# A change to a kernel

A Trainium2 kernel in Tile. Each change is traced through the code before it is run; then its result is given, and at the end why.

## The inputs

From the reference program:

~~~python
D_MODEL = 1024
BATCH = 1
SEQ = 256
DEPTH = 1
D_CONV = D_MODEL // 2
D_POOL = D_MODEL // 2
D_SC = D_MODEL // 2
CONV_A_K = 31
SC_K = 3
POOL_WINDOWS = (2, 4, 8, 16)
N_POOL_GROUPS = len(POOL_WINDOWS)
POOL_GROUP_DIM = D_POOL // N_POOL_GROUPS
POOL_OUT_DIM = D_MODEL // N_POOL_GROUPS
MAX_WINDOW = max(POOL_WINDOWS)
N_BRANCH = 3
PROJ_SPLITS = (D_CONV, 2 * D_CONV, 2 * D_CONV + D_POOL, 2 * D_CONV + D_POOL + D_SC,
               2 * D_CONV + D_POOL + 2 * D_SC, 2 * D_CONV + D_POOL + 3 * D_SC)
D_IN_PROJ = 2 * D_CONV + D_POOL + 3 * D_SC + N_BRANCH * D_MODEL
N_MEM = 256
XATTN_HEADS = 4
XATTN_HEAD_DIM = D_MODEL // XATTN_HEADS
MOE_GROUPS = 4
EXPERTS_PER_GROUP = 4
N_EXPERTS = MOE_GROUPS * EXPERTS_PER_GROUP
EXPERT_TOP_K = 2
D_EXPERT = D_MODEL // 4
EPS = 1e-6
GRID_W = 64
ATT_HEADS = 8
ATT_KV_HEADS = 2
ATT_HEAD_DIM = 64
ATT_Q_DIM = ATT_HEADS * ATT_HEAD_DIM
ATT_KV_DIM = ATT_KV_HEADS * ATT_HEAD_DIM
ATT_BLOCK = 128
ROPE_THETA = 10000.0
X_HEADS = 4
def setup_inputs(seed=0):
    out = dict(first_inputs(seed))
    for name, value in second_inputs(seed + 1).items():
        if name != "x":
            out[name + "_2"] = value
    return out
def setup_inputs(seed=0):
    import zlib
    import numpy as np
    out = dict(_drawn_inputs(seed))
    spreads = {}
    factors = {'pool_scale': 3.448,
     'norm_x_g': 8.0,
     'norm_mem_g': 3.503,
     'b_rg': 28.109,
     'b_re': 22.265,
     'q_norm_g_2': 8.0,
     'k_norm_g_2': 6.54,
     'conv_b_2': 3.912,
     'hg_lb_2': 2.778,
     'hg_out_norm_g_2': 3.006}
    for name, (base, spread) in spreads.items():
        noise = np.random.default_rng([zlib.crc32(name.encode()), seed]).standard_normal(out[name].shape)
        drawn = base * np.exp(spread * noise) if base else spread * noise
        out[name] = jnp.asarray(drawn.astype(out[name].dtype))
    for name, factor in factors.items():
        out[name] = (out[name] * factor).astype(out[name].dtype)
    return out
~~~

## The kernel

This version passes the check below. Parts that the changes do not touch are left out, as marked.

~~~python
import copy
from contextlib import ExitStack, contextmanager
import numpy as np
import concourse.bacc as bacc
import concourse.bass as bass
import concourse.tile as tile
from concourse import mybir
from concourse.bass_utils import run_bass_kernel_spmd
F32 = mybir.dt.float32
F32R = mybir.dt.float32r
U8 = mybir.dt.uint8
AF = mybir.ActivationFunctionType
# ... lines 13 to 15 left out
P = 128
T = 256
D = 1024
EPS = 1e-6
PE = ("pe", None)
# ... lines 21 to 25 left out
def weight_plan():
# ... lines 27 to 32 left out
    def both(name, groups, turn, rows=np.arange(1024)):
        for t in range(0, 8, turn):
            for cols in groups:
                for k in range(t, t + turn, 2):
# ... lines 37 to 94 left out
VOFF = {}
# ... lines 96 to 100 left out
class Act:
    def __init__(self, hi, lo, nk):
        self.hi, self.lo, self.nk = hi, lo, nk
# ... lines 104 to 120 left out
        self.pe, self.on, self.done, self.busy = False, None, False, False
# ... lines 122 to 129 left out
class Clock:
    LAG = 0.13
    def __init__(self):
        self.free = {"pe": 0.0, "dve": 0.0, "act": 0.0, "dma": 1.7}
        self.log, self.last, self.func = {}, 0.0, None
    @staticmethod
    def span(ap):
        row = ap.ap[0][0]
        lo = ap.offset % row
        return ap.tensor.name, lo, lo + sum(s * (n - 1) for s, n in ap.ap[1:]) + 1
    def when(self, reads, writes=(), eng=None):
        t = 0.0
        for aps, every in ((reads, False), (writes, True)):
            for ap in aps:
                name, lo, hi = self.span(ap)
                for e in self.log.get(name, ()):
                    if (every or e[3]) and e[0] < hi and lo < e[1] and not e[4] == eng == "pe":
                        t = max(t, e[2] + (self.LAG + (0.12 if eng == "pe" else 0.0) if e[4] else 0.0))
        return t
    def issue(self, eng, cost, reads, writes, lag=0.0):
        end = max(self.free[eng], self.when(reads, writes, eng)) + cost
        self.free[eng] = end
        end += lag
        for ap in writes:
            name, lo, hi = self.span(ap)
            l = [e for e in self.log.get(name, ()) if not (lo <= e[0] and e[1] <= hi)]
            l.append([lo, hi, end, True, eng])
            self.log[name] = l
        for ap in reads:
            name, lo, hi = self.span(ap)
            l = self.log.setdefault(name, [])
            for e in l:
                if not e[3] and e[4] == eng and e[0] == lo and e[1] == hi:
                    e[2] = max(e[2], end)
                    break
            else:
                l.append([lo, hi, end, False, eng])
# ... lines 167 to 184 left out
                cost = 0.069 + n / 960.0 * (6.7 if name == "reciprocal" else 1.0)
                if name in ("scalar_tensor_tensor", "tensor_scalar") and any(size(x) == 1 for x in reads) and n > 1:
                    cost += 0.06
            else:
                cost = 0.093 + n / 1200.0
                f = next((x for x in args if isinstance(x, AF)), AF.Copy)
                if f not in self.BASE and f != c.func:
                    cost += 1.28
                    c.func = f
            c.issue(self.key, cost, reads, writes)
            return fn(out, *args, **kw)
        return call
class Net:
# ... lines 198 to 204 stand in the diff
        self.dbg = dbg or {}
        self.c = Clock()
        self.V = Engine(self.c, tc.nc.vector, "dve")
        self.S = Engine(self.c, tc.nc.scalar, "act")
        self.rings = {}
        pool = lambda name, bufs, **kw: ctx.enter_context(tc.tile_pool(name=name, bufs=bufs, **kw))
        self.cpool = pool("const", 1)
        self.stg = pool("stg", self.STG)
        self.wsp = pool("wsp", 4)
        self.big = pool("big", 8)
        self.sml = pool("sml", 3)
        self.ps = pool("ps", 8, space=PSUM)
# ... lines 217 to 221 left out
        self.live, self.held = [], {}
        self.pieces, off = [], 0
        for name, _, rows, cols in PLAN:
# ... lines 225 to 231 left out
    def name(self, s):
        self.uid += 1
        return f"{s}{self.uid}"
    def tile(self, pool, shape, dt, tag, bufs):
        t = pool.tile(shape, dt, tag=tag, name=self.name(tag), bufs=bufs)
        name, ring = t.tensor.name, self.rings.setdefault((id(pool), tag), [])
        if len(ring) >= bufs:
            busy = self.busy() if tag == "b" else {x.tensor.name for x in self.kept.get(tag, {}).values()}
            old = min([x for x in ring if x not in busy] or ring, key=self.c.used)
            self.c.born(name, self.c.used(old))
            ring.remove(old)
        ring.append(name)
        return t
    @contextmanager
    def phase(self, name, **tags):
        with self.tc.tile_pool(name=name, bufs=1) as p:
            old, self.ph = getattr(self, "ph", None), (p, tags)
            yield
            self.ph = old
    def t4(self, dt=F32):
        p, tags = self.ph
# ... lines 253 to 255 left out
    def pad(self, w):
        p, tags = self.ph
        t = self.tile(p, [P, 4 * tags["padw"]], F32, "pad", tags["pad"])
        return t[:, :4 * w].rearrange("p (a t) -> p a t", a=4)
    def t8(self, dt=F32):
        return self.tile(self.big, [P, 8, T], dt, "t8", 8)
    def t1(self, w=256):
        return self.tile(self.sml, [P, 256], F32, "t1", 4)[:, :w]
    def t2(self, tag="t2", bufs=2, pool=None):
        return self.tile(pool or self.sml, [P, 2, T], F32, tag, bufs)
    def col(self, w, tag="col", bufs=8):
        return self.tile(self.sml, [P, 16 if tag == "col" else 8], F32, tag, bufs)[:, :w]
    def row(self, tag, bufs=1, pool=None):
        return self.tile(pool or self.sml, [P, T], F32, tag, bufs)
    def vec(self, name, i, n=1):
        o, _ = VOFF[name]
        return self.vecs[:, o + i:o + i + n]
    @staticmethod
    def bc(r, n):
        return r[:, None, :].to_broadcast([P, n, T])
# ... lines 276 to 278 left out
    def spawn(self, gen, prio):
        t = Task(gen, prio, self.now)
        self.tasks.append(t)
        self.tasks.sort(key=lambda x: x.prio)
        return t
# ... lines 284 to 295 left out
        at = t.at()
# ... lines 297 to 301 left out
    def wait(*ts):
        yield None, lambda: max(t.ready for t in ts) if all(t.done for t in ts) else None
    def splits(self, urgent):
        c, f = self.c, self.c.free
        for n, eng, lim, tag in ((self.n_lo, "dve", self.LO - 1, ("wlo", self.LO)),
# ... lines 307 to 312 left out
            at = max(c.when([src] + ([self.whi[n]] if eng == "dve" else [])), self.room(*tag))
# ... lines 314 to 323 left out
    def room(self, tag, bufs):
        ring = self.rings.get((id(self.wsp), tag), [])
        kept = {x.tensor.name for x in self.kept[tag].values()}
        return 0.0 if len(ring) < bufs else min((self.c.used(x) for x in ring if x not in kept), default=0.0)
    def split_weight(self, eng, n, src):
        w = src.shape[1]
        if eng == "act":
            hi = self.tile(self.wsp, [P, 1024], F32R, "whi", self.HI)[:, :w]
            self.S.copy(hi, src)
            self.whi[n] = hi
            self.n_hi += 1
        else:
            lo = self.tile(self.wsp, [P, 1024], F32R, "wlo", self.LO)[:, :w]
            self.V.tensor_sub(lo, src, self.whi[n])
            self.wlo[n] = lo
# ... lines 339 to 346 left out
    def cost(self, n):
        name, nk, nc, _ = self.pieces[n]
        return nk * nc / 1024 * (1.3 if name.startswith("w_e") else 2.7)
    def load(self, most=1 << 30):
        while self.n_dma < min(len(self.pieces), most):
            _, nk, nc, off = self.pieces[self.n_dma]
# ... lines 353 to 364 left out
    def lend(self, n):
        self.lending = True
        for _ in range(n):
            t = self.t8().rearrange("p a t -> p (a t)")
# ... lines 369 to 375 left out
        at = c.when([], [out])
# ... lines 377 to 392 left out
    def need(self, t, until=None):
# ... lines 394 to 413 left out
    def drain(self, *ts):
        for t in ts:
            self.need(t)
    def bank(self, n=1):
        def free():
            if len(self.live) + n > self.banks:
                return None
            ring, busy = self.rings.get((id(self.ps), "b"), []), self.busy()
            idle = sorted(self.c.used(x) for x in ring if x not in busy)
            k = n - 1 - (8 - len(ring))
            return 0.0 if k < 0 else idle[k] if k < len(idle) else None
        yield "pe", free
        bs = [self.bank_tile() for _ in range(n)]
        return bs[0] if n == 1 else bs
    def acquire(self, tag, n, most):
        yield None, lambda: 0.0 if self.held.get(tag, 0) + n <= most else None
        self.held[tag] = self.held.get(tag, 0) + n
# ... lines 431 to 441 left out
    def unbank(self, *bs):
        for b in bs:
            self.live.remove(b.tensor.name)
    def gtile(self):
        self.banks = self.BANKS
        room = lambda: len(self.busy()) <= 6
        while not room():
            self.need(next((g[1] for g in self.groups if g[1] is not None), self.tasks[0]), room)
        self.gowner.append(None)
        return Group(self.gbanks(2))
    def gbanks(self, n):
        self.groups.append([[], None])
        bs = []
        for _ in range(n):
# ... lines 456 to 458 left out
    def evac(self, gen, act=None, ks=(), prio=0):
        t = self.spawn(gen, prio)
# ... lines 461 to 466 left out
    def take(self, name):
        nm, nk, ncol, _ = self.pieces[self.used]
# ... lines 469 to 472 left out
        hi, lo = self.whi.pop(self.used), self.wlo.pop(self.used)
        self.used += 1
        return [(hi[:, k * ncol:(k + 1) * ncol], lo[:, k * ncol:(k + 1) * ncol]) for k in range(nk)]
# ... lines 476 to 479 left out
        at = self.c.when(aps, out)
        while at > self.now + 0.1 and self.advance():
            pass
    def mm(self, out, lhsT, rhs, start, stop):
        n = size(rhs)
        slow = rhs.dtype == F32
        self.c.issue("pe", max(0.107 if slow else 0.027, 0.0022 + n * (4 if slow else 1) / 2400.0), [lhsT, rhs], [out])
        self.nc.tensor.matmul(out, lhsT, rhs, start=start, stop=stop, skip_group_check=True)
    def transpose(self, out, in_, ident):
        self.c.issue("pe", 0.213, [in_], [out])
        self.nc.tensor.transpose(out, in_, ident)
    def lin(self, name, act, npc=4, nm=4):
        ps = self.gtile()
        nk, k = sum(self.pieces[self.used + i][1] for i in range(npc)), 0
        for _ in range(npc):
            for whi, wlo in self.take(name):
                self.block(act, k)
                self.settle((whi, wlo, act.hi[:, k], act.lo[:, k]), ps.flat)
                for m in range(nm):
                    ms = slice(m * P, (m + 1) * P)
                    self.mm(ps[:, m], whi[:, ms], act.hi[:, k], k == 0 and m % 2 == 0, False)
                    self.mm(ps[:, m], whi[:, ms], act.lo[:, k], False, False)
# ... lines 502 to 505 left out
    def lin_both(self, name, act, turn):
        pss = [self.gtile() for _ in range(2)]
        for t in range(0, 8, turn):
            for ps in pss:
                for k in range(t, t + turn, 2):
                    for i, (whi, wlo) in enumerate(self.take(name)):
                        self.block(act, k + i)
                        self.settle((whi, wlo, act.hi[:, k + i], act.lo[:, k + i]), ps.flat)
# ... lines 514 to 524 left out
        for _ in range(npc):
# ... lines 526 to 544 left out
        return Act(*[self.tile(p, [P, 2, T], F32R, "ea", 6) for _ in range(2)], nk)
# ... lines 546 to 563 left out
        self.S.activation(s, ms, AF.Abs_reciprocal_sqrt, bias=self.eps if eps is None else eps)
# ... lines 565 to 567 left out
        self.V.scalar_tensor_tensor(a, ms, eps, seed, op0=ALU.add, op1=ALU.mult)
        self.V.scalar_tensor_tensor(a, a, -0.5, seed, op0=ALU.mult, op1=ALU.mult)
        self.V.scalar_tensor_tensor(out, a, 1.5, seed, op0=ALU.add, op1=ALU.mult)
# ... lines 571 to 598 left out
    def rms(self, tiles, r, rc=None):
# ... lines 600 to 614 left out
    def memory(self, mem, gname, act, r=None, rc=None):
        m, st = self.t8(), self.Sum(self, "macc")
# ... lines 617 to 631 left out
    def k_proj(self, name, act, g, kT, rt, r):
        ps = self.lin(name, act)
        def ev():
            yield from self.wait(rt)
# ... lines 636 to 639 left out
    def v_proj(self, name, act, g, v, rt, rc):
        ps = self.lin_tok(name, act)
        def ev():
            yield from self.wait(rt)
# ... lines 644 to 649 left out
        self.V.tensor_reduce(nb, ps, axis=AX.X, op=ALU.max)
# ... lines 651 to 661 left out
    def scales(self, rt, rc, by):
        sc = [self.col(2, "scl", 4) for _ in range(2)]
        def gen():
            yield from self.wait(rt)
# ... lines 666 to 679 left out
    def xhead(self, h, q, kT, v, out, deps, vdep, sc):
        yield from self.wait(*deps)
# ... lines 682 to 703 left out
        self.unbank(b)
    def xattn(self, name, act, rt, rc, kT, v, kdep, vdep, fill):
        out = self.new_act()
        self.warm(AF.Exp)
        sct, sc = self.scales(rt, rc, 1.0 / 16)
        def ev(q, ps):
            for s in self.PAIRS:
                self.S.copy(q[:, s], ps[:, s])
                yield
        for g in range(2):
# ... lines 714 to 716 left out
            for h in (2 * g, 2 * g + 1):
                t = self.spawn(self.xhead(h, q, kT, v, out, (qd, kdep[g], sct), vdep, sc), 1)
# ... lines 719 to 721 left out
    def consts(self):
# ... lines 723 to 743 left out
        self.ident = c[:, 0:128]
# ... lines 745 to 751 left out
    def warm_up(self):
        b = self.bank_tile()
        for _ in range(self.WARM):
            self.mm(b[:, :P], self.ones1024, self.ones1024, True, True)
        self.unbank(b)
# ... lines 757 to 760 left out
    def late_consts(self):
# ... lines 762 to 765 left out
        m32 = self.t8().rearrange("p a t -> p (a t)")[:, :7 * P].rearrange("p (l t) -> p l t", l=7)
        self.dma(nc.sync, m32, a["masks"])
        nc.gpsimd.tensor_copy(self.masks, m32)
    def router_gain(self):
        yield None, lambda: self.c.when([self.wr32])
        for k in range(8):
            self.V.tensor_scalar(self.wr[:, k], self.wr32[:, k], self.vec("norm_ffn_g", k), None, op0=ALU.mult)
# ... lines 773 to 777 left out
    def mixer(self, raw, rt, r, act, keys, values):
        V, S = self.V, self.S
# ... lines 780 to 782 left out
        def a_ev(g, ps):
            yield from self.wait(rt)
# ... lines 785 to 797 left out
        conv = self.spawn(self.conv_a(apad, a_done, aact), 5)
# ... lines 799 to 802 left out
        def c_ev(g, ps):
            s = self.t2("ev", 2)
            S.copy(s, ps[:, 0:2])
# ... lines 806 to 812 left out
        def conv_c():
            for b in range(4):
                yield from self.wait(*c_done[:b // 2 + 1])
# ... lines 816 to 818 left out
                for j in (1, 2):
                    V.scalar_tensor_tensor(cc[:, b], cpad[:, b, j:j + T], wj(j), cc[:, b],
                                           op0=ALU.mult, op1=ALU.add)
                yield
        cconv = self.spawn(conv_c(), 1)
        cact = self.new_act(4)
        ps = self.lin(w, act)
        def cb_ev(ps):
            yield from self.wait(cconv)
            for g, s in enumerate(self.PAIRS):
# ... lines 829 to 832 left out
        def gates(n=2):
# ... lines 834 to 838 left out
            for _ in range(n):
# ... lines 840 to 844 left out
        merged = [self.v4() for _ in range(2)]
        mdep = [None, None]
        def c_out(g, ps):
            yield from self.wait(g2[g][1])
# ... lines 849 to 854 left out
        bands = self.t8().rearrange("p a t -> p (a t)")[:, :1536].rearrange("p (b t) -> p b t", b=4)
        self.dma(self.nc.sync, bands, self.a["bands"])
        ps = self.lin_tok(w, act)
        u = self.ph[0].tile([P, 2, 512], F32, name="u")
        def u_ev(ps):
            for i in range(2):
                S.copy(u[:, i], ps[i])
# ... lines 862 to 864 left out
        def pool_task():
            yield from self.wait(ud)
            for g in range(2):
                b = yield from self.bank()
# ... lines 869 to 875 left out
                self.unbank(b)
                yield
        pt = self.spawn(pool_task(), 1)
        g1 = gates()
        self.need(pt)
        def p_out(g, ps, dep):
            yield from self.wait(g1[g][1], dep)
            for s in self.PAIRS:
                t = self.t2()
                for i in range(2):
                    m = s.start + i
                    V.scalar_tensor_tensor(t[:, i], ps[:, m], self.vec("pool_scale", 4 * g + m),
                                           g1[g][0][:, m], op0=ALU.mult, op1=ALU.mult)
# ... lines 889 to 891 left out
        for g in range(2):
            ps = self.gtile()
            (whi, wlo), = self.take("w_pool_grp")
            for m in range(4):
                ms, k = slice(m * P, (m + 1) * P), 2 * g + m // 2
                self.mm(ps[:, m], whi[:, ms], pact.hi[:, k], m % 2 == 0, False)
                self.mm(ps[:, m], whi[:, ms], pact.lo[:, k], False, False)
# ... lines 899 to 905 left out
        def a_out(g, ps):
            yield from self.wait(g0[g][1], mdep[g])
            ts = [self.t2("ev", 2) for _ in self.PAIRS]
# ... lines 909 to 911 left out
            for j, (t, s) in enumerate(zip(ts, self.PAIRS)):
# ... lines 913 to 915 left out
            for j, t in enumerate(ts):
# ... lines 917 to 920 left out
        self.drain(*[t for t in mact.dep[4:5]])
        return mact
    def conv_a(self, apad, done, aact):
        V, S = self.V, self.S
        acc = self.v4()
        for g in range(2):
            yield from self.wait(done[g])
# ... lines 928 to 932 left out
            for j in range(1, 31):
                for b in bs:
                    V.scalar_tensor_tensor(acc[:, b], apad[:, b, j:j + T], w(b, j), acc[:, b],
                                           op0=ALU.mult, op1=ALU.add)
# ... lines 937 to 939 left out
        b = yield from self.bank()
# ... lines 941 to 946 left out
        st = self.Sum(self, "macc")
        for s in self.PAIRS:
            st.add(acc[:, s])
        yield PE
        self.mean_bc(var, st.acc, self.ones512)
# ... lines 952 to 954 left out
        self.unbank(b)
        yield
        for i in range(4):
            V.scalar_tensor_tensor(acc[:, i], acc[:, i], self.vec("ln_a_g", i), rl, op0=ALU.mult, op1=ALU.mult)
            S.activation(acc[:, i], acc[:, i], AF.Silu, bias=self.vec("ln_a_b", i))
            yield
        for g, s in enumerate(self.PAIRS):
            self.split(aact, 2 * g, 2, acc[:, s])
            yield
    def residual(self, name, act, gname, turn=0):
        nxt = self.new_act() if gname else None
        st = self.Sum(self)
        ts = []
        def ev(g, ps):
# ... lines 969 to 976 left out
            for j in range(2):
                k = 4 * g + 2 * j
                st.add(self.x[:, k:k + 2])
                yield
        both = self.lin_both(name, act, turn) if turn else None
        for g in range(2):
            ps = next(both) if turn else self.lin(name, act)
            ts.append(self.evac(ev(g, ps), nxt, range(4 * g, 4 * g + 4)))
        return nxt, st, ts
    def rms_task(self, st, after, r, rc=None, prio=0):
        def gen():
            if after is not None:
                yield from self.wait(after)
                self.warm(AF.Abs_reciprocal_sqrt)
            yield from self.rms(st.tiles, r, rc)
        return self.spawn(gen(), prio)
    def pc(self, w):
        return self.col(2 * w, "rt", 24).rearrange("p (i e) -> p i e", i=2)
    def first_max(self, src):
        V = self.V
        b4 = lambda t: t.to_broadcast([P, 2, 4])
        mx, oh, im = self.pc(1), self.pc(4), self.pc(1)
        V.tensor_reduce(mx, src, axis=AX.X, op=ALU.max)
        V.tensor_tensor(oh, src, b4(mx), op=ALU.is_ge)
        V.tensor_mul(oh, oh, self.idx4[:, None, :].to_broadcast([P, 2, 4]))
        V.tensor_reduce(im, oh, axis=AX.X, op=ALU.max)
        V.tensor_tensor(oh, oh, b4(im), op=ALU.is_equal)
        return mx, oh
    def route(self, rc, sel):
        V, S = self.V, self.S
        bank = yield from self.bank()
        lg = bank[:, 0:40].rearrange("p (i e) -> p i e", i=2)
# ... lines 1009 to 1014 stand in the diff
        for i in range(2):
            V.scalar_tensor_tensor(l[:, i], lg[:, i], rc[:, i:i + 1], self.br, op0=ALU.mult, op1=ALU.add)
        mg, ohg = self.first_max(l[:, :, 0:4])
        yield PE
        rkp = bank[:, 64:72].rearrange("p (i g) -> p i g", i=2)
        cnt = bank[:, 72:76]
        self.mm(rkp[:, 0], self.tri, ohg[:, 0], False, True)
        self.mm(rkp[:, 1], self.ones, ohg[:, 0], False, False)
        self.mm(rkp[:, 1], self.tri, ohg[:, 1], False, True)
        for i in range(2):
            self.mm(cnt, self.ones, ohg[:, i], False, i == 1)
        eg, sg = self.pc(4), self.pc(1)
# ... lines 1027 to 1030 left out
        for i in range(2):
            V.tensor_mul(pr[:, i], le[:, i], ohg[:, i, :, None].to_broadcast([P, 4, 4]))
# ... lines 1033 to 1041 left out
        V.tensor_reduce(rk, rm, axis=AX.X, op=ALU.add)
        for g in range(4):
            for i in range(2):
                V.tensor_scalar(sel[:, i, g], self.iota, rk[:, i], ohg[:, i, g:g + 1],
                                op0=ALU.is_equal, op1=ALU.mult)
# ... lines 1047 to 1049 left out
        V.tensor_reduce(cm[:, 0], cnt, axis=AX.X, op=ALU.max)
        V.tensor_copy(self.most, cm[:, 0])
        self.unbank(bank)
        V.tensor_reduce(sg, eg, axis=AX.X, op=ALU.add)
        l2 = self.pc(4)
        V.scalar_tensor_tensor(l2, oh1, -3.0e38, ls, op0=ALU.mult, op1=ALU.add)
        _, oh2 = self.first_max(l2)
        V.tensor_add(oh1, oh1, oh2)
        V.tensor_mul(ex, ex, oh1)
        V.tensor_reduce(s2, ex, axis=AX.X, op=ALU.add)
        V.tensor_mul(s2, s2, sg)
        V.reciprocal(s2, s2)
        sv = self.col(16).rearrange("p (i e) -> p i e", i=2)
# ... lines 1063 to 1074 stand in the diff
        self.V.scalar_tensor_tensor(s, h[:, T:2 * T], sc[:, 1 + e:2 + e], s, op0=ALU.mult, op1=ALU.mult)
        yield PE
        for j in range(2):
            self.transpose(h[:, j * P:(j + 1) * P], s[:, j * P:(j + 1) * P], self.ident)
        yield
# ... lines 1080 to 1087 stand in the diff
            self.mm(h, xh[:, k], wlo, False, False)
            self.mm(h, xl[:, k], whi, False, k == nk - 1)
            k += 1
        return k
    def down_mm(self, y, ea, k, whi, wlo, first, last):
        for half in range(2):
            o, cs = y[half], slice(half * 512, (half + 1) * 512)
# ... lines 1095 to 1101 stand in the diff
        past = p.tile([P, 2, 1], F32, name="past")
# ... lines 1103 to 1112 stand in the diff
            V.tensor_sub(lo, s, hi)
            return hi, lo
        for g in range(4):
            sel = p.tile([P, 2, P], F32R, tag="osel", name=self.name("osel"))
            selT = p.tile([P, T], F32R, tag="oselT", name=self.name("oselT"))
            for i in range(2):
                V.tensor_scalar(sel[:, i], self.iota, past[:, i], ohg[:, i, g:g + 1], op0=ALU.is_equal, op1=ALU.mult)
            b = bank()
# ... lines 1121 to 1129 stand in the diff
                self.gather_split(xg[:, 0, k], xg[:, 1, k], b, k)
            y = gt().flat
            for e in range(4):
                h, k = bank(), 0
                ups, downs = loads[4 * g + e]
                for n in ups:
# ... lines 1136 to 1148 stand in the diff
                V.tensor_sub(yt[:, 1, cs], y[half], yt[:, 0, cs])
            for half in range(2):
                o = gt()
                for m in range(4):
                    for c in range(2):
                        d = (4 * half + m) * P
                        self.mm(o[:, m], yt[:, c, d:d + P], selT, c == 0 and m % 2 == 0, c == 1)
                for s in self.PAIRS:
                    k = slice(4 * half + s.start, 4 * half + s.stop)
                    V.tensor_add(self.x[:, k], self.x[:, k], o[:, s])
    def gather(self, out, xh, xl, sel, k):
        for n, (xp, i) in enumerate([(xp, i) for i in range(2) for xp in (xh, xl)]):
            self.mm(out, xp[:, i, k * P:(k + 1) * P], sel[:, i], n == 0, n == 3)
    def gather_split(self, hi, lo, ps, k):
        g = self.vec("norm_ffn_g", k)
        self.S.activation(hi, ps, AF.Copy, scale=g)
        self.V.scalar_tensor_tensor(lo, ps, g, hi, op0=ALU.mult, op1=ALU.subtract)
    def moe(self, st, xdone, fill):
        V, S = self.V, self.S
        p = self.ph[0]
        rc = self.col(2, "rc", 2)
        rt = self.rms_task(st, xdone[1], None, rc)
        xh, xl = [self.t8(F32R).rearrange("p a t -> p (a t)").rearrange("p (i d) -> p i d", i=2) for _ in range(2)]
        sel = p.tile([P, 2, 4, P], F32R, name="sel")
        sc = p.tile([P, 4, 8], F32, name="sc")
        self.most = p.tile([P, 1], mybir.dt.int32, name="most")
        def xtok():
            for half in range(2):
                yield from self.wait(xdone[half])
                for i in range(2):
                    b = yield from self.bank()
                    for j in range(4):
                        self.transpose(b[:, j * P:(j + 1) * P], self.x[:, half * 4 + j, i * P:(i + 1) * P], self.ident)
                    yield
                    cs = slice(half * 512, half * 512 + 512)
                    S.copy(xh[:, i, cs], b)
                    V.tensor_sub(xl[:, i, cs], b, xh[:, i, cs])
                    self.unbank(b)
                    yield
        def routing():
# ... lines 1189 to 1197 stand in the diff
        loads = [(of("w_e_gu", e), of("w_e_down", e)) for e in range(16)]
# ... lines 1199 to 1243 stand in the diff
            gs = slice(g * P, (g + 1) * P)
            (h,), k = self.gbanks(1), 0
            for _ in range(4):
                for wb in self.take("w_e_gu"):
                    self.settle(wb + (xgh[:, k, gs], xgl[:, k, gs]), [h])
                    k = self.up_mm(h, xgh[:, :, gs], xgl[:, :, gs], [wb], k)
                    self.run()
            ea = self.new_ea()
            t = self.groups[-1][1] = self.spawn(self.expert_hidden(h, sc[:, g], e % 4, ea), 0)
            return ea, t
        def combine(g, y, after):
            yt = self.t8(F32R).rearrange("p a t -> p (a t)").rearrange("p (c d) -> p c d", c=2)
            for j in range(2):
                cs = slice(j * 512, j * 512 + 512)
                S.copy(yt[:, 0, cs], y[j])
                V.tensor_sub(yt[:, 1, cs], y[j], yt[:, 0, cs])
                yield
            for m in range(8):
                if m % 4 == 0:
                    yield "pe", lambda: 0.0 if after is None else after.ready if after.done else None
                for c in range(2):
                    self.mm(dn[m // 2][:, m % 2], yt[:, c, m * P:(m + 1) * P], selT[:, g],
# ... lines 1266 to 1268 left out
        for e in range(16):
            (ea, t), nxt = nxt, hidden(e + 1) if e < 15 else None
            if e == self.BACK:
# ... lines 1272 to 1277 left out
            for k in range(2):
                (whi, wlo), = self.take("w_e_down")
                self.settle((whi, wlo, ea[0][:, k], ea[1][:, k]), y)
                self.down_mm(y, ea, k, whi, wlo, e % 4 == 0 and k == 0, e % 4 == 3 and k == 1)
                self.run()
            if e % 4 == 3:
                last = own[1] = self.spawn(combine(e // 4, y, last), 0)
# ... lines 1285 to 1287 left out
    def block1(self):
        x = self.x
        self.dma(self.nc.sync, self.vecs, self.a["vecs"])
        for i, (k, n) in enumerate(((0, 2), (2, 2), (4, 4))):
# ... lines 1292 to 1294 left out
        raw, act, st, r = self.new_act(), self.new_act(), self.Sum(self), self.row("r", 2)
        def parts():
            for k in range(0, 8, 2):
# ... lines 1298 to 1300 left out
                st.add(x[:, k:k + 2])
                yield
        def start():
            yield from self.wait(rt)
            late = None
            for k in range(0, 8, 2):
                h = self.t2()
                for i in range(2):
                    self.V.scalar_tensor_tensor(h[:, i], x[:, k + i], self.vec("norm_mix_g", k + i), r,
                                                op0=ALU.mult, op1=ALU.mult)
# ... lines 1311 to 1316 left out
        pt = self.spawn(parts(), 1)
        raw.dep = [pt] * 8
        rt = self.rms_task(st, pt, r, None, 1)
        act.dep = [self.spawn(start(), 1)] * 8
        rm, rmc = self.row("rm"), self.col(2, "rmc", 1)
        vd, kd, mt, tl = [], [], [], []
        def keys(load):
# ... lines 1324 to 1328 left out
            self.spawn(self.router_gain(), 9)
            tl.extend((self.t8(), self.t8().rearrange("p a t -> p (a t)").rearrange("p (i d) -> p i d", i=2)))
# ... lines 1331 to 1336 left out
        act, st, xd = self.residual("w_o", mact, "norm_x_g", 4)
        rc = self.col(2, "rc", 2)
        rt = self.rms_task(st, xd[1], None, rc)
        self.show("x1", x)
        with self.phase("xattn", t4=2):
            o = self.xattn("w_xq", act, rt, rc, tl[1], tl[2], kd, vd, values)
            self.drain(*o.dep)
# ... lines 1344 to 1346 left out
        _, st, xd = self.residual("w_xo", o, None)
        self.show("x2", x)
        self.kT2 = self.t8()
        def fill2():
            self.kd2 = [self.k_proj("w_xkv_2", mem2, g, self.kT2, self.mt2[1], self.rm2) for g in range(2)]
        with self.phase("moe"):
            dn = self.moe(st, xd, fill2)
        return dn
    def between(self, dn):
        V, x = self.V, self.x
# ... lines 1357 to 1359 left out
        st, sg = self.Sum(self), self.Sum(self, "macc")
        r, rc, rf = self.row("r", 2), self.col(2, "rc", 2), self.row("rl")
        def first():
# ... lines 1363 to 1369 left out
            for j in range(4):
                k = 2 * j
                st.add(x[:, k:k + 2])
# ... lines 1373 to 1375 left out
            b, c = bs = yield from self.bank(2)
            self.mean_bc(b[:, :T], st.acc, self.ones1024)
            self.mean_bc(c[:, :T], sg.acc, self.ones1024)
            yield
            def mix(o, w):
                m = self.small(w)
                V.tensor_scalar(m, b[:, o:o + w], EPS, None, op0=ALU.mult)
# ... lines 1383 to 1385 left out
            self.mean_col(b[:, T:T + 2], st.acc)
# ... lines 1387 to 1391 left out
        def second():
            yield from self.wait(t)
# ... lines 1394 to 1397 left out
            self.unbank(*bs)
        def scale():
            yield from self.wait(t2)
            for k in range(8):
                V.scalar_tensor_tensor(x[:, k], x[:, k], self.vec("norm_f_g", k), rf, op0=ALU.mult, op1=ALU.mult)
                yield
        t = self.spawn(first(), 0)
        t2 = self.spawn(second(), 1)
        act.dep = [t] * 8
        self.xt = self.spawn(scale(), 8)
        return act, t, t2, r, rc
    def mixer2(self, act, rt, rct, r, rc):
        V, S = self.V, self.S
# ... lines 1411 to 1416 left out
        def bounds():
# ... lines 1418 to 1424 left out
            V.tensor_scalar(lbm, lb, -1.0, 1.0, op0=ALU.mult, op1=ALU.add)
            yield
        bt = self.spawn(bounds(), 3)
        p = self.ph[0]
        w = "w_in_2"
        f, kk, qq = [self.t8().rearrange("p (d a) t -> p d a t", d=2) for _ in range(3)]
# ... lines 1431 to 1434 left out
        def f_ev(d, ps):
            yield from self.wait(rt, bt)
# ... lines 1437 to 1440 left out
            for b in range(4):
                V.tensor_scalar(f[:, d, b], f[:, d, b], lbm[:, d, b:b + 1], lb[:, d, b:b + 1],
                                op0=ALU.mult, op1=ALU.add)
# ... lines 1444 to 1452 left out
        def a_ev(ps):
            for s in self.PAIRS:
                S.copy(qa[:, s], ps[:, s])
# ... lines 1456 to 1460 left out
        def k_ev(ps):
            yield from self.wait(rt)
# ... lines 1463 to 1467 left out
        heads = self.spawn(self.gqa(qa, ka, vt, deps, sqs, rct, rc), 2)
        deps["f"] = [self.evac(f_ev(d, self.lin(w, act))) for d in range(2)]
        deps["q"] = self.evac(mul_r(q, self.lin(w, act), AF.Silu))
        deps["hg"] = hg = self.spawn(self.hgrn(f, kk, qq, q, vt, sg, deps), 1)
        def v_ev(g, ps):
            yield from self.wait(rct)
# ... lines 1474 to 1478 left out
        def g_ev(ps):
            yield from self.wait(deps["k"])
# ... lines 1481 to 1498 left out
    def gqa(self, qa, ka, vt, deps, sqs, rt, rc):
        V, S = self.V, self.S
        rq, rk = self.v4(), self.row("rk", 1, self.ph[0])[:, None]
        self.pairs, self.mact = [], None
        def pair(b):
            yield from self.acquire("prob", 2, 4)
            bs = yield from self.bank(2)
            sc = [x.rearrange("p (a t) -> p a t", a=2) for x in bs]
            probs = []
            for j in range(2):
                rows = slice(64 * j, 64 * j + 64)
                for i in range(2):
                    self.mm(sc[j][:, i], rq[rows, b, i * P:(i + 1) * P], rk[rows, 0], i == 0, True)
            yield
            for j in range(2):
                p = yield from self.softmax(sc[j], *[t[:, :, b, j] for t in qs])
                probs.append(p)
                self.unbank(bs[j])
                yield
            yield None, lambda: 0.0 if len(deps["v"]) == 2 else None
            yield from self.wait(*deps["v"])
# ... lines 1520 to 1526 left out
            ob = yield from self.bank()
# ... lines 1528 to 1534 left out
            S.copy(qa[:, b], o)
            self.unbank(ob)
            yield None, lambda: None if self.mact is None else 0.0
            mact = self.mact
            S.copy(mact.hi[:, b], qa[:, b])
            V.tensor_sub(mact.lo[:, b], qa[:, b], mact.hi[:, b])
            mact.mark(b)
        yield from self.wait(deps["a"], rt)
        b = yield from self.bank()
# ... lines 1544 to 1548 left out
        qs = [self.col(16).rearrange("p (i b j) -> p i b j", i=2, b=4) for _ in range(2)]
        fl = [t.rearrange("p i b j -> p i (b j)") for t in qs]
        rb = rc[:, :, None].to_broadcast([P, 2, 8])
# ... lines 1552 to 1570 left out
        yield from self.wait(deps["k"])
# ... lines 1572 to 1586 left out
    def hgrn(self, f, kk, qq, q, vt, sg, deps):
        V, S = self.V, self.S
        flat = lambda t: t.rearrange("p a t -> p (a t)")
        yield from self.wait(*deps["f"], deps["q"])
# ... lines 1591 to 1593 left out
        at = self.t8().rearrange("p (i n) t -> p i n t", i=2)
# ... lines 1595 to 1685 left out
        yield from self.wait(*deps["v"], self.sgd)
        self.tails = [self.spawn(tail(n), 1) for n in (0, 2)]
    def squared(self, st, y, banks, gname):
        V, S = self.V, self.S
# ... lines 1690 to 1701 left out
    def lin_post(self, name, act, gname, gnext, fill=None, col=False, together=False):
        y, st = self.t8(), self.Sum(self, "macc")
# ... lines 1704 to 1708 left out
    def post(self, y, st, after, gnext, fill=None, col=False):
        V, x = self.V, self.x
# ... lines 1711 to 1715 left out
        def fin():
            yield from self.wait(rt, after)
# ... lines 1718 to 1763 left out
    def ffn(self, act, rt, r):
        V, S = self.V, self.S
        def hidden(i, ps, ea):
            yield from self.wait(rt)
# ... lines 1768 to 1786 left out
        def group(i):
            ps = self.lin("w_up_2", act)
            ea = self.new_act(2)
# ... lines 1790 to 1793 left out
        for i in range(0, 22, 2):
            if i < 18:
                ahead.append(group(i + 4))
            ea = ahead.pop(0)
# ... lines 1798 to 1801 left out
        y, st = self.t8(), self.Sum(self, "macc")
# ... lines 1803 to 1806 left out
    def block2(self, dn, out):
# ... lines 1808 to 1822 left out
        with self.phase("xattn2", t4=2):
            o = self.xattn("w_xq_2", act, rt, rc, self.kT2, v, self.kd2, vd, fill)
            self.drain(*o.dep)
        act, rt, r = self.lin_post("w_xo_2", o, "post_x_g_2", "pre_ffn_g_2")
        self.show("x6", self.x)
        with self.phase("ffn", t4=2, pad=2, padw=258):
            y, st, t = self.ffn(act, rt, r)
# ... lines 1830 to 1910 left out
~~~

## The check

Each version is built for the chip and then run in the instruction-level simulator with its race detector on. The run must end, and the outputs must be finite and agree with the reference within bounds. A version can fail by a data race, a semaphore race, a deadlock, NaN or inf, wrong values, a read of memory that it has not written, or a refusal by the build. The simulator fills memory that was never written with NaN and refuses most reads of bytes that still belong to an earlier tile. Tile gives a tile its slot at its first write; tiles of one tag take their slots in the order in which the code first writes them, while other ready work may be reordered; a deadlock over slots is found when the kernel is built.

## Change 1, to the kernel above

~~~diff
--- before.py
+++ after.py
@@ -198,7 +198,7 @@
     BANKS, MORE = 4, 6
     HI, LO, STG = 4, 3, 6
     AHEAD = 1.5
-    LEND, BACK = 3, 14
+    LEND, BACK = 5, 14
     MARGIN = 2.0
     def __init__(self, ctx, tc, aps, dbg=None):
         self.ctx, self.tc, self.nc, self.a = ctx, tc, tc.nc, aps
@@ -1009,6 +1009,8 @@
         for k in range(8):
             for i in range(2):
                 self.mm(lg[:, i], self.x[:, k, i * P:(i + 1) * P], self.wr[:, k], i == 0 and k == 0, k == 7)
+            if k % 2 and k < 7:
+                yield PE
         l = self.t1(40).rearrange("p (i e) -> p i e", i=2)
         b4 = lambda t: t.to_broadcast([P, 2, 4])
         yield
@@ -1063,12 +1065,14 @@
         V.tensor_copy(sv[:, :, 0:1], rc[:, :, None])
         V.tensor_mul(sv[:, :, 1:5], ex, b4(s2))
         self.sv = sv
-    def slot_scalars(self, out, bank, sel, g):
-        o = bank[:, g * 8:g * 8 + 5]
-        for i in range(2):
-            self.mm(o, sel[:, i].bitcast(F32), self.sv[:, i, 0:5], i == 0 and g == 0, i == 1)
-        self.V.tensor_copy(out, o)
-        self.V.tensor_scalar(out[:, 1:5], out[:, 1:5], out[:, 0:1], None, op0=ALU.mult)
+    def slot_scalars(self, out, bank, sels):
+        n = len(sels)
+        b = bank[:, :8 * n].rearrange("p (g e) -> p g e", g=n)[:, :, 0:5]
+        for g, sel in enumerate(sels):
+            for i in range(2):
+                self.mm(b[:, g], sel[:, i].bitcast(F32), self.sv[:, i, 0:5], i == 0 and g == 0, i == 1)
+        self.V.tensor_copy(out[:, :, 0:5], b)
+        self.V.tensor_mul(out[:, :, 1:5], out[:, :, 1:5], out[:, :, 0:1].to_broadcast([P, n, 4]))
     def expert_hidden(self, h, sc, e, ea):
         s = self.tile(self.ph[0], [P, T], F32, "hs", 2)
         self.S.activation(s, h[:, 0:T], AF.Silu, scale=sc[:, 0:1])
@@ -1080,8 +1084,8 @@
         hv = h[:, :T].rearrange("p (j t) -> p j t", j=2)
         self.S.copy(ea[0], hv)
         self.V.tensor_sub(ea[1], hv, ea[0])
-    def new_ea(self):
-        return [self.tile(self.ph[0], [P, 2, P], F32R, "mea", 4) for _ in range(2)]
+    def new_ea(self, bufs=4):
+        return [self.tile(self.ph[0], [P, 2, P], F32R, "mea", bufs) for _ in range(2)]
     def up_mm(self, h, xh, xl, wb, k, nk=8):
         for whi, wlo in wb:
             self.mm(h, xh[:, k], whi, k == 0, False)
@@ -1095,7 +1099,7 @@
             self.mm(o, ea[0][:, k], whi[:, cs], first, False)
             self.mm(o, ea[0][:, k], wlo[:, cs], False, False)
             self.mm(o, ea[1][:, k], whi[:, cs], False, last)
-    def overflow(self, xh, xl, loads):
+    def overflow(self, xh, xl, loads, room):
         V, S = self.V, self.S
         p = self.ph[0]
         ohg, rk = self.routed
@@ -1103,10 +1107,13 @@
         V.tensor_scalar(past, rk, float(-P), None, op0=ALU.add)
         bank = lambda: self.ps.tile([P, 512], F32, tag="b", name=self.name("b_"))
         gt = lambda: Group([bank() for _ in range(2)])
+        st, hl, xg, yt = [t.rearrange("p a t -> p (a t)") for t in room]
+        xg = xg.rearrange("p (c k t) -> p c k t", c=2, k=8)
+        yt = yt.rearrange("p (c d) -> p c d", c=2)
+        turn = [0]
         def load(n):
-            s = p.tile([P, 1024], F32, tag="ost", name=self.name("ost"))
-            hi = p.tile([P, 1024], F32R, tag="ohi", name=self.name("ohi"))
-            lo = p.tile([P, 1024], F32R, tag="olo", name=self.name("olo"))
+            turn[0] ^= 1024
+            s, hi, lo = st[:, turn[0]:turn[0] + 1024], hl[:, :1024], hl[:, 1024:]
             off = self.pieces[n][3]
             self.nc.sync.dma_start(s, self.a["wstream"][off:off + P * 1024].rearrange("(p w) -> p w", p=P))
             S.copy(hi, s)
@@ -1121,9 +1128,9 @@
             for i in range(2):
                 self.transpose(b[:, i * P:(i + 1) * P], sel[:, i].bitcast(F32), self.ident)
             S.copy(selT, b[:, :T])
-            sc = p.tile([P, 8], F32, tag="osc", name=self.name("osc"))[:, 0:5]
-            self.slot_scalars(sc, bank(), sel, 0)
-            xg = p.tile([P, 2, 8, P], F32R, tag="oxg", name=self.name("oxg"))
+            sc = p.tile([P, 1, 8], F32, tag="osc", name=self.name("osc"))
+            self.slot_scalars(sc, bank(), [sel])
+            sc = sc[:, 0, 0:5]
             for k in range(8):
                 b = bank()[:, :P]
                 self.gather(b, xh, xl, sel, k)
@@ -1136,13 +1143,12 @@
                     hi, lo = load(n)
                     k = self.up_mm(h, xg[:, 0], xg[:, 1], [(hi[:, c * 512:(c + 1) * 512], lo[:, c * 512:(c + 1) * 512])
                                                            for c in range(2)], k)
-                ea = self.new_ea()
+                ea = self.new_ea(2)
                 for _ in self.expert_hidden(h, sc, e, ea):
                     pass
                 for k in range(2):
                     hi, lo = load(downs[k])
                     self.down_mm(y, ea, k, hi, lo, e == 0 and k == 0, e == 3 and k == 1)
-            yt = p.tile([P, 2, 1024], F32R, tag="oy", name=self.name("oy"))
             for half in range(2):
                 cs = slice(half * 512, half * 512 + 512)
                 S.copy(yt[:, 0, cs], y[half])
@@ -1189,9 +1195,36 @@
             yield from self.wait(rt)
             yield from self.route(rc, sel)
         xt, ro = self.spawn(xtok(), 1), self.spawn(routing(), 0)
+        selT = p.tile([P, 4, T], F32R, name="selT")
+        xgh, xgl = [p.tile([P, 8, 4 * P], F32R, name=n) for n in ("xgh", "xgl")]
+        def scalars():
+            yield from self.wait(ro)
+            b = yield from self.bank()
+            self.slot_scalars(sc, b, [sel[:, :, g] for g in range(4)])
+            self.unbank(b)
+        def selt():
+            yield from self.wait(ro)
+            for j in range(2):
+                b = yield from self.bank()
+                for g in range(2):
+                    for i in range(2):
+                        self.transpose(b[:, g * T + i * P:g * T + (i + 1) * P], sel[:, i, 2 * j + g].bitcast(F32),
+                                       self.ident)
+                yield
+                S.copy(selT[:, 2 * j:2 * j + 2], b.rearrange("p (g t) -> p g t", g=2))
+                self.unbank(b)
+        def gathers(k):
+            yield from self.wait(ro, xt)
+            b = yield from self.bank()
+            self.gather(b, xh, xl, sel.rearrange("p i g s -> p i (g s)"), k)
+            yield
+            self.gather_split(xgh[:, k], xgl[:, k], b, k)
+            self.unbank(b)
+        gd = [self.spawn(gathers(k), 1) for k in range(8)]
+        sct, sT = self.spawn(scalars(), 2), self.spawn(selt(), 3)
         self.warm(AF.Exp)
         fill()
-        self.drain(ro, xt)
+        self.drain(ro, xt, *gd, sct, sT)
         while self.tasks:
             self.need(self.tasks[0])
         of = lambda nm, e: [i for i, x in enumerate(PLAN) if x[:2] == (nm, e)]
@@ -1199,45 +1232,18 @@
         ET = mybir.EngineType
         most = self.nc.values_load(self.most[0:1, 0:1], engines=[ET.PE, ET.Activation, ET.DVE, ET.SP],
                                    min_val=0, max_val=T)
+        room = [self.t8()] + [self.t8(F32R) for _ in range(3)]
         clock = copy.deepcopy(self.c.__dict__)
         with self.phase("ovf"):
             with self.tc.If(most > P):
-                self.overflow(xh, xl, loads)
+                self.overflow(xh, xl, loads, room)
         self.c.__dict__.update(clock)
         self.lend(self.LEND)
         with self.phase("moe1"):
-            return self.experts(xh, xl, sel, sc)
-    def experts(self, xh, xl, sel, sc):
+            return self.experts(xgh, xgl, sc, selT)
+    def experts(self, xgh, xgl, sc, selT):
         V, S = self.V, self.S
-        p = self.ph[0]
-        selT = p.tile([P, 4, T], F32R, name="selT")
-        xgh, xgl = [p.tile([P, 8, 4 * P], F32R, name=n) for n in ("xgh", "xgl")]
-        def scalars():
-            b = yield from self.bank()
-            for g in range(4):
-                self.slot_scalars(sc[:, g, 0:5], b, sel[:, :, g], g)
-            self.unbank(b)
-        def selt():
-            for j in range(2):
-                b = yield from self.bank()
-                for g in range(2):
-                    for i in range(2):
-                        self.transpose(b[:, g * T + i * P:g * T + (i + 1) * P], sel[:, i, 2 * j + g].bitcast(F32),
-                                       self.ident)
-                yield
-                S.copy(selT[:, 2 * j:2 * j + 2], b.rearrange("p (g t) -> p g t", g=2))
-                self.unbank(b)
-        def gathers(k):
-            b = yield from self.bank()
-            self.gather(b, xh, xl, sel.rearrange("p i g s -> p i (g s)"), k)
-            yield
-            self.gather_split(xgh[:, k], xgl[:, k], b, k)
-            self.unbank(b)
-        gd = [self.spawn(gathers(k), 1) for k in range(8)]
-        sct = self.spawn(scalars(), 2)
-        sT = self.spawn(selt(), 3)
         self.warm(AF.Silu)
-        self.drain(*gd, sct, sT)
         dn = [self.bank_now().rearrange("p (a t) -> p a t", a=2) for _ in range(4)]
         def hidden(e):
             g = e // 4
~~~

### Trace

1. The hunks in order.
 - `LEND` goes from 3 to 5: five `t8` slots (8 in all) are lent to weight staging.
 - `route` gains `yield PE` after k = 1, 3, 5, inside the logits accumulation.
 - `slot_scalars` takes a list, does all its matmuls, then one copy and one `tensor_mul`.
 - `new_ea` gains `bufs`; the overflow passes 2.
 - `overflow` gains `room`: four `t8` tiles replace tags `ost`, `ohi`, `olo`, `oxg`, `oy`.
 - `sc` in the overflow becomes [P,1,8].
 - `selT`, `xgh`, `xgl` and the scalars, selt and gathers tasks move from `experts` (phase `moe1`) to `moe` (phase `moe`), before the routing drain.
 - `experts` has new arguments and loses its drain.

2. `route`: does a yield break the accumulation? `start` is true only at i = 0, k = 0, which clears the bits of the whole bank. Then i = 1, k = 0 finds clear bits and overwrites, and k = 1..7 add. The generator resumes at k = 2, 4, 6 with the same `bank`, still held because `self.unbank(bank)` stands much later. A matmul from another task goes to its own bank, so its start flag cannot clear these bits. The operands are `self.x` and `self.wr`; the printed tasks alive here only read `self.x`. The sum stays intact.

3. `slot_scalars` with n = 4: `bank[:, :32]` becomes [P,4,8], cut to 0:5. Matmul g=0, i=0 starts and g=0, i=1 adds. g=1, i=0 has start False; the columns 8..12 were cleared with the bank and not written since, so it overwrites, and i=1 adds. Groups 2 and 3 go the same way with disjoint columns. The Trainium skill's PSUM page gives exactly this idiom: first flag only on the first matmul in the bank, disjoint columns. The copy to `out[:, :, 0:5]` matches [P,4,5].
 The multiply writes columns 1:5 and reads 1:5 and column 0. Column 0 is not written, and the in-place elements coincide. VectorE with two SBUF inputs at partition 0 is legal. Previously the same products came from a pointer scalar. Copy then multiply are on one engine through SBUF, and Tile tracks that dependency.

4. Callers: `[sel[:, :, g] for g in range(4)]` gives [P,2,P] each, and `sel[:, i]` is [P,P]. In the overflow, `[sel]` with n = 1 gives b [P,1,5] and out `sc[:, :, 0:5]`. Then `sc = sc[:, 0, 0:5]` is bound after the write; `expert_hidden` reads 0:1 and 1+e:2+e up to column 4. All are written. In `experts`, `sc[:, g]` has 8 columns and only 0..4 are read.

5. Moved tasks: who writes their inputs? `scalars` reads `self.sv` and `sel`; both are set in `route`, and `yield from self.wait(ro)` comes first. `selt` waits `ro`. `gathers` waits `ro, xt`, so xh and xl are complete. `self.ident` is older. Each task takes one bank at a time and gives it back; `selt` writes columns 0..511 of its bank, fully covered, before the copy. The gather sums four matmuls over 512 columns, one bank.

6. Can the cooperative tasks lock up against `fill()`? `fill2` calls `k_proj`, hence `gtile`, which runs `self.need(...)` until no more than 6 banks are busy. A task in `gathers` waiting on `ro` holds nothing, since the wait precedes `self.bank()`. A gather past its bank needs nothing further to finish. `route` holds one bank and then waits for no other task. No circular hold appears. The body of `need` is left out.

7. The removed drain: `self.drain(*gd, sct, sT)` in `experts` is replaced by `self.drain(ro, xt, *gd, sct, sT)` in `moe`, ahead of the If. So xgh, xgl, selT and sc are traced before `hidden(0)`, and Tile derives the waits. The overflow does not write any of them. `dn` takes four banks with none held by gathers.

8. Overflow views: each room tile is [P,8,256], flat 2048. `xg` as (c k t) is 2·8·128 = 2048. `yt` as (c d) is 2·1024. `hl` gives hi 0:1024 and lo 1024:2048. `turn[0] ^= 1024` gives 1024, 0, 1024, ...; the slice ends at 2048 at most. First load: DMA into st[1024:2048], copy to hi, subtract into lo, matmuls. Second load: DMA into st[0:1024]; hi is rewritten after the first piece's matmuls by a tracked write-after-read. Each loaded piece is consumed before the next `load`, for ups and downs alike, so no held view goes stale. `xg` for group 1 is written after group 0's last up matmul is traced; `yt` is the same. Dtypes: st is F32 for the DMA, the other three are F32R as the old tags were.

9. `new_ea(2)`: one call makes two tiles, filling both slots. Expert 1's pair is first written in `expert_hidden`, after expert 0's `down_mm` calls are traced. Those depend only on expert 0's data and weights, so the slots come free; no loop of waits forms.

10. Slots of `t8` inside the If: live are xh, xl (the overflow gathers read them) and `kT2`, 3 in all; room adds 4, making 7 of 8. Is `mem2` also live? If its hi and lo tiles were read again in block2, the sum would be 9 and the build would deadlock. The relevant block2 lines are left out. But `memory(..., r=None, rc=None)` can be called without r, and `self.rm2` is kept. Moreover `mixer2` needs f, kk, qq, an act pair, `kT2` and `at`, already 7 of 8. That points to recomputation rather than holding. With the last `mem2` reader in `fill2`, traced before room, 7 fits.

11. After the If: xh, xl and room are dead. `kT2` 1 + lent 5 = 6, leaving 2 for `yt` in `combine` at e = 3, 7, 11. Before, kT2 + xh + xl + 3 lent = 6 while gathering. From e = 14 on the loans are returned as their pieces are split; those lines are left out.

12. Space: the `moe` phase now keeps selT 4096 + xgh 16384 + xgl 16384 = 36864 bytes beside the ovf pool. The printed ovf tags are osel 1024, oselT 1024, mea 2048, hs 2048 = 6144, plus past and osc, at most tens of bytes. The old peak was 36864 + moe1's mea 4096 + hs 2048 = 43008. Growth is tens of bytes; the total cannot be formed, as pools and constants are partly left out.

13. The clock: room is made before `copy.deepcopy`, so its births survive the restore. The clock steers only emission order; Tile sets the real waits.

14. Weighing: values, flags, shapes and ordering close. The riskiest new access is the four `room` tiles first written inside the If while xh, xl and `kT2` live; the count 7 of 8 closes it, provided `mem2` is dead there. Left over are a slot deadlock if `mem2` lives on, and a refusal for space over a few bytes. The forecast is a pass.

Verdict before the run: it passes the check (chance of passing: 75 in 100).

### Result

The version passed the check.

## Why change 1 passed

A near version deadlocked:

~~~text
DeadlockException: Deadlock detected!
Tile o584_4161 (needed by I-4144, BassTileConditionalBlock from kernel.py::1237) is waiting for a slot of tag 't8' of pool 'big' (bufs=8); only 3 of that tag's slots are held (by t8505_3650, t8507_3655, t8508_3656), but this control-flow block can't start until as many are free as its body uses.
If the tiles on a line above must be live at the same time, raise bufs= for their tag or give some of them another tag.
  line 1911, in kernel: with tile.TileContext(nc) as tc:
~~~

From that version to this one (the hunks that bear on the fault; 2 others are left out):

~~~diff
--- before.py
+++ after.py
@@ -1100,5 +1100,5 @@
             self.mm(o, ea[0][:, k], wlo[:, cs], False, False)
             self.mm(o, ea[1][:, k], whi[:, cs], False, last)
-    def overflow(self, xh, xl, loads):
+    def overflow(self, xh, xl, loads, room):
         V, S = self.V, self.S
         p = self.ph[0]
@@ -1108,9 +1108,11 @@
         bank = lambda: self.ps.tile([P, 512], F32, tag="b", name=self.name("b_"))
         gt = lambda: Group([bank() for _ in range(2)])
-        wide = lambda dt: self.big.tile([P, 8, T], dt, tag="t8", name=self.name("o"), bufs=8)
+        st, hl, xg, yt = [t.rearrange("p a t -> p (a t)") for t in room]
+        xg = xg.rearrange("p (c k t) -> p c k t", c=2, k=8)
+        yt = yt.rearrange("p (c d) -> p c d", c=2)
+        turn = [0]
         def load(n):
-            s = wide(F32).rearrange("p a t -> p (a t)")[:, :1024]
-            hl = wide(F32R).rearrange("p a t -> p (a t)")
-            hi, lo = hl[:, :1024], hl[:, 1024:]
+            turn[0] ^= 1024
+            s, hi, lo = st[:, turn[0]:turn[0] + 1024], hl[:, :1024], hl[:, 1024:]
             off = self.pieces[n][3]
             self.nc.sync.dma_start(s, self.a["wstream"][off:off + P * 1024].rearrange("(p w) -> p w", p=P))
@@ -1130,5 +1132,4 @@
             self.slot_scalars(sc, bank(), [sel])
             sc = sc[:, 0, 0:5]
-            xg = wide(F32R).rearrange("p a t -> p (a t)").rearrange("p (c k t) -> p c k t", c=2, k=8)
             for k in range(8):
                 b = bank()[:, :P]
@@ -1149,5 +1150,4 @@
                     hi, lo = load(downs[k])
                     self.down_mm(y, ea, k, hi, lo, e == 0 and k == 0, e == 3 and k == 1)
-            yt = wide(F32R).rearrange("p a t -> p (a t)").rearrange("p (c d) -> p c d", c=2)
             for half in range(2):
                 cs = slice(half * 512, half * 512 + 512)
@@ -1233,8 +1233,9 @@
         most = self.nc.values_load(self.most[0:1, 0:1], engines=[ET.PE, ET.Activation, ET.DVE, ET.SP],
                                    min_val=0, max_val=T)
+        room = [self.t8()] + [self.t8(F32R) for _ in range(3)]
         clock = copy.deepcopy(self.c.__dict__)
         with self.phase("ovf"):
             with self.tc.If(most > P):
-                self.overflow(xh, xl, loads)
+                self.overflow(xh, xl, loads, room)
         self.c.__dict__.update(clock)
         self.lend(self.LEND)
~~~

The place most likely to break is the `t8` budget at `with self.tc.If(most > P):`. The deciding rule, as the message puts it, is that this control-flow block can't start until as many slots of the tag are free as its body uses.

The near version made `t8` tiles inside the body through `wide`. `load` made two per piece. With 4 up and 2 down pieces, 4 experts, plus `xg` and `yt`, that is 50 per group and 200 in all. The message shows 3 of 8 slots held, so 5 were free and the block never started. Its demand was likely the full 8; the message gives no figure.

By the running `uid`, the held tiles are likely `kT2` (505), `xh` (507) and `xl` (508), with `rc` taking 506. The `If` body reads `xh` and `xl`, and `kT2` is needed later, so none of the three can be freed first.

Here `room = [self.t8()] + [self.t8(F32R) for _ in range(3)]` makes exactly four tiles before the block, and `load` only reslices `st` and `hl`. So 3 + 4 = 7 of 8. The near version's deadlock came at build time, so nothing reached a chip.

The trace in hindsight. The forecast was right. Step 10 decided it with 3 held plus 4 in `room`, 7 of 8. The near version's message confirms the count of three holders, whose names are inferred from the `uid`, and so closes that step's doubt about `mem2`: its pair beside `xh`, `xl` and `kT2` would make five. Step 10 rested there on left-out `block2` lines and a guess from `mixer2`. It did not state the rule that the block waits for all its slots, though its count meets that rule. Steps 6 and 11 also leaned on left-out lines (`need`, the return of loans), and step 12 on an unformed total; the pass settles the build side of all three. Recounted, 43008 and 6144 bytes hold.

To carry over. When a conditional body's scratch moves into a shared tag of which a tile that the body does not use is held across the block (`kT2` here), count all the slots held when the block starts plus the other tiles of that tag its body uses. Rotating many tiles of that tag inside the body is not the same as reslicing a few made before it.
